# Two-layer hybrid trunk: gated FFNs, stick-breaking attention, retention, pooling, layer norm

A Trainium2 kernel in Tile, and a series of changes to it. Each change is traced through the code, then its result is given.

The kernel runs two layers over 304 token columns held transposed, with 1024 features as eight chunks of 128 partitions in the two tiles of `h`. Weights stream from DRAM through `wraw`, are split into high and low `F32R` parts by the scalar and vector engines, and `dense` issues three matmuls per weight tile into a PSUM tile. Attention, retention and normalisation are Python generators: `pump` steps up to two of them at each `dense`, `defer` and `tick` delay small jobs, and `start` and `advance` step the epilogues. Under `tc.manual_schedule()` the order is that of the code, and no line sets a semaphore: the framework derives the waits from the recorded tile accesses and gives slots out of pools such as `psa` (five banks) and `tmp`. The last `Norm` ends in `finish`, which normalises columns `META:T` of `h` and stores them to `y_d`.

## The inputs

The reference program's inputs, by name, type and shape:

~~~text
x_prompt: float32 [1, 256, 1024]
x_sample: float32 [1, 32, 1024]
cache_sb_k: float32 [2, 1, 512, 8, 128]
cache_sb_v: float32 [2, 1, 512, 8, 128]
state_ret: float32 [2, 1, 4, 128, 256]
state_pool: float32 [2, 1, 15, 1024]
meta_tokens: float32 [16, 1024]
w_in: float32 [2, 1024, 10240]
ret_norm_g: float32 [2, 4, 256]
pool_mix_w: float32 [2, 4, 256, 256]
pool_scale: float32 [2, 1024]
w_branch: float32 [2, 3, 1024, 1024]
w_out: float32 [2, 1024, 1024]
ffn1_up: float32 [2, 1024, 5632]
ffn1_down: float32 [2, 2816, 1024]
ffn2_up: float32 [2, 1024, 5632]
ffn2_down: float32 [2, 2816, 1024]
ln_g: float32 [2, 3, 1024]
ln_b: float32 [2, 3, 1024]
~~~

## The kernel

This version passes the check below.

~~~python
import math
from contextlib import ExitStack
import numpy as np
import concourse.bass as bass
import concourse.tile as tile
from concourse import mybir
from concourse._compat import with_exitstack
F32 = mybir.dt.float32
F32R = mybir.dt.float32r
AF = mybir.ActivationFunctionType
ALU = mybir.AluOpType
D = 1024
KD = 8
SEQ = 256
DEPTH = 2
SMP = 32
PAST = 512
META = 16
MP = META + SEQ
T = MP + SMP
HR = 4
DV = 256
HS = 8
POOLB = 15
DFF = 2816
KF = DFF // 128
EPS = 1e-5
ALPHA = (2 * DEPTH) ** 0.25
EPS_S = EPS / (ALPHA * ALPHA)
SCALE = 128.0 ** -0.5
TW = T + 2
UCHUNKS = 16
TPD = 8
NRAW = 5
AHEAD = 3
TPB = 8
NT_T = 16
LN_SET, SIG_SET = "natural_log_exp_and_others", "sigmoid_and_others"
NT_W = 7
def weight_tiles(l):
    out = []
    def chunk(name, pre, ks, n):
        for k in ks:
            out.append((name, pre, k, n))
    for j in range(KF):
        chunk("ffn1_up", (l,), range(KD), j)
        chunk("ffn1_up", (l,), range(KD), KF + j)
    for n in range(KD):
        chunk("ffn1_down", (l,), range(KF), n)
    for g in range(2):
        for base in (32, 40, 24):
            for i in range(4):
                chunk("w_in", (l,), range(KD), base + 4 * g + i)
    for n in range(24):
        chunk("w_in", (l,), range(KD), n)
    for n in range(KD):
        chunk("w_in", (l,), range(KD), 64 + n)
        chunk("w_branch", (l, 1), range(KD), n)
    for n in POOL_ORDER:
        chunk("w_in", (l,), range(KD), 48 + n)
    for n in range(KD):
        chunk("w_in", (l,), range(KD), 56 + n)
        chunk("w_branch", (l, 0), range(KD), n)
    for g in POOL_GROUPS:
        for n in range(2):
            chunk("pool_mix_w", (l, g), range(2), n)
    for n in range(KD):
        chunk("w_in", (l,), range(KD), 72 + n)
        chunk("w_branch", (l, 2), range(KD), n)
    for n in range(KD):
        chunk("w_out", (l,), range(KD), n)
    for j in range(KF):
        chunk("ffn2_up", (l,), range(KD), j)
        chunk("ffn2_up", (l,), range(KD), KF + j)
    for n in range(KD):
        chunk("ffn2_down", (l,), range(KF), n)
    return out
POOL_GROUPS = (3, 2, 1, 0)
POOL_ORDER = tuple(2 * g + i for g in POOL_GROUPS for i in range(2))
def tables():
    t = {}
    t["ident"] = np.eye(128, dtype=np.float32)
    t["ones"] = np.full((128, 128), 1.0 / 1024, np.float32)
    i = np.arange(128)
    low = (i[None, :] < i[:, None]).astype(np.float32)
    t["low"] = low
    d1 = np.zeros((128, 416), np.float32)
    d1[:, 16:144] = 1 - low
    d1[:, 288:416] = 1 - low
    t["d1p"] = d1
    r = np.arange(128) % 32
    c = np.arange(32)
    vn = (c[None, :] < r[:, None]).astype(np.float32)
    cm = np.arange(16)
    vm = ((cm[None, :] < r[:, None]) & (r[:, None] < 16)).astype(np.float32)
    vis = np.concatenate([vn, vm], 1)
    t["vis"] = vis
    d1s = np.zeros((128, 560), np.float32)
    d1s[:, 512:] = 1 - vis
    t["d1s"] = d1s
    half = 64
    inv = np.float32(10000.0) ** (-np.arange(half, dtype=np.float32) / np.float32(half))
    pos = np.concatenate([np.arange(MP), META + PAST + np.arange(SMP)]).astype(np.float32)
    ang = (inv[:, None].astype(np.float32) * pos[None, :]).astype(np.float32)
    cos = np.cos(ang).astype(np.float32)
    sin = np.sin(ang).astype(np.float32)
    cos2 = np.concatenate([cos, cos], 0)
    sin2 = np.concatenate([sin, -sin], 0)
    t["rot"] = np.stack([cos2, sin2], 1)
    lg = np.log1p(-np.exp(np.linspace(math.log(1.0 / 32), math.log(1.0 / 512), HR)))
    dec = np.zeros((128, HR, MP), np.float32)
    decc = np.zeros((128, HR, 48), np.float32)
    qsc = np.zeros((128, HR, SMP), np.float32)
    ksc = np.zeros((128, HR, 4), np.float32)
    m = np.arange(128)
    for h in range(HR):
        dl = np.arange(MP)[None, :] - m[:, None]
        dec[:, h] = np.where(dl >= 0, np.exp(lg[h] * np.maximum(dl, 0)), 0)
        dc = np.arange(48)[None, :] - np.arange(48)[:, None]
        same = (np.arange(48)[None, :] < 16) == (np.arange(48)[:, None] < 16)
        decc[:48, h] = np.where((dc >= 0) & same, np.exp(lg[h] * np.maximum(dc, 0)), 0)
        qsc[:, h] = np.exp(lg[h] * (np.arange(SMP) + 1.0))[None, :]
        ksc[:, h, 0] = np.exp(lg[h] * (MP - 1.0 - m))
        ksc[:, h, 1] = np.exp(lg[h] * (MP - 1.0 - 128 - m))
        ksc[:16, h, 2] = np.exp(lg[h] * (15.0 - np.arange(16)))
        ksc[16:48, h, 3] = np.exp(lg[h] * (31.0 - np.arange(32)))
    t["dec"], t["decc"], t["qsc"], t["ksc"] = dec, decc, qsc, ksc
    corr = np.ones((128, 4, 16), np.float32)
    for g in range(4):
        w = 2 ** (g + 1)
        corr[:, g] = (w / np.minimum(np.arange(16) + 1, w))[None, :]
    t["corr"] = corr
    t["eps"] = np.stack([np.full(128, EPS_S), np.full(128, EPS)], 1).astype(np.float32)
    return t, [float(np.exp(lg[h] * 32.0)) for h in range(HR)]
TABLES, GAMMA32 = tables()
TAB_OFF = {}
_o = 0
for _k, _v in TABLES.items():
    TAB_OFF[_k] = (_o, _v.shape[1:])
    _o += int(np.prod(_v.shape[1:]))
TAB_W = _o
VEC_RG, VEC_PS = 96, 112
VEC_W = 128
@with_exitstack
def trunk(ctx, tc, xT, wts, kc_d, vc_d, s0_d, sp_d, vec_d, tab_d, y_d, kv_d, ret_d, pool_d):
    nc = tc.nc
    PSUM = bass.MemoryType.PSUM
    const = ctx.enter_context(tc.tile_pool(name="const", bufs=1))
    quad = ctx.enter_context(tc.tile_pool(name="quad", bufs=21))
    wraw = ctx.enter_context(tc.tile_pool(name="wraw", bufs=NRAW))
    whl = ctx.enter_context(tc.tile_pool(name="whl", bufs=4))
    tmp = ctx.enter_context(tc.tile_pool(name="tmp", bufs=2))
    psd = ctx.enter_context(tc.tile_pool(name="psd", bufs=3, space=PSUM))
    psa = ctx.enter_context(tc.tile_pool(name="psa", bufs=5, space=PSUM))
    V, A, G, PE, SP = nc.vector, nc.scalar, nc.gpsimd, nc.tensor, nc.sync
    def newquad(name, dt=F32):
        return quad.tile([128, 4, TW], dt, tag="q", name=name)
    def pair(name):
        return [newquad(f"{name}{i}") for i in range(2)]
    def pair_r(name):
        return ([newquad(f"{name}h{i}", F32R) for i in range(2)],
                [newquad(f"{name}l{i}", F32R) for i in range(2)])
    def t304(name, dt=F32):
        return tmp.tile([128, T], dt, tag="t", name=name, bufs=NT_T)
    def t560(name):
        return tmp.tile([128, 560], F32, tag="w", name=name, bufs=NT_W)
    def pa():
        return psa.tile([128, 512], F32, tag="a", name="pa")
    def tt(e, out, a, b, op):
        e.tensor_tensor(out=out, in0=a, in1=b, op=op)
    def stt(e, out, a, s, b, op0, op1):
        e.scalar_tensor_tensor(out=out, in0=a, scalar=s, in1=b, op0=op0, op1=op1)
    def act(out, in_, f=AF.Copy, **kw):
        A.activation(out, in_, f, **kw)
    tab = const.tile([128, TAB_W], F32, name="tab")
    vec = const.tile([128, VEC_W], F32, name="vec")
    onesr = const.tile([128, 2, 128], F32R, name="onesr")
    def TB(k):
        o, s = TAB_OFF[k]
        ap = tab[:, o:o + int(np.prod(s))]
        if len(s) == 2:
            ap = ap.rearrange("p (a b) -> p a b", a=s[0])
        return ap
    ident = TB("ident")
    ntiles = wts.shape[0] * TPD
    raws, his, los = {}, {}, {}
    state = {"raw": 0, "blk": 0, "pos": 0}
    def fetch(i):
        if i < wts.shape[0]:
            raws[i] = wraw.tile([128, TPD * 128], F32, tag="raw", name="raw")
            SP.dma_start(out=raws[i], in_=wts[i])
    def prep_hi(b):
        if b * TPB < ntiles:
            hi = whl.tile([128, TPB * 128], F32R, tag="hi", name="whi", bufs=AHEAD + 2)
            act(hi, raws[b])
            his[b] = hi
    def prep_lo(b):
        if b * TPB < ntiles:
            lo = whl.tile([128, TPB * 128], F32R, tag="lo", name="wlo", bufs=AHEAD + 1)
            tt(V, lo, raws[b], his[b].bitcast(F32), ALU.subtract)
            los[b] = lo
            raws.pop(b)
            fetch(b + NRAW)
    def begin(h, hl):
        A.preload_act_table_set(SIG_SET)
        raws[0] = wraw.tile([128, TPD * 128], F32, tag="raw", name="raw")
        parts = ((0, 2), (2, 4), (4, 8))
        for a, b in parts:
            q = slice(a % 4, a % 4 + b - a)
            SP.dma_start(out=raws[0][:, a * 128:b * 128], in_=wts[0, :, a * 128:b * 128])
            SP.dma_start(out=h[a // 4][:, q, 0:T], in_=xT[a // 4, :, q])
        for i in range(1, NRAW):
            fetch(i)
        hi = whl.tile([128, TPB * 128], F32R, tag="hi", name="whi", bufs=AHEAD + 2)
        lo = whl.tile([128, TPB * 128], F32R, tag="lo", name="wlo", bufs=AHEAD + 1)
        for a, b in parts:
            p = slice(a * 128, b * 128)
            act(hi[:, p], raws[0][:, p])
            tt(V, lo[:, p], raws[0][:, p], hi[:, p].bitcast(F32), ALU.subtract)
            for n in range(a, b):
                split(hl[0][n // 4][:, n % 4, 0:T], hl[1][n // 4][:, n % 4, 0:T], h[n // 4][:, n % 4, 0:T])
        his[0], los[0] = hi, lo
        raws.pop(0)
        fetch(NRAW)
        prep_hi(1)
        state["blk"] = 1
    def wtile():
        p = state["pos"]
        state["pos"] += 1
        b = p // TPB
        while state["blk"] <= b + AHEAD:
            prep_hi(state["blk"] + 1)
            prep_lo(state["blk"])
            state["blk"] += 1
        his.pop(b - 1, None)
        los.pop(b - 1, None)
        hi, lo = his[b], los[b]
        o = (p % TPB) * 128
        return hi[:, o:o + 128], lo[:, o:o + 128]
    side = []
    def pump(n=2):
        for g in list(side[:n]):
            try:
                next(g)
            except StopIteration:
                side.remove(g)
    def drain():
        while side:
            pump(2)
    later = []
    def defer(n, fn):
        later.append([n, fn])
    def flush_later():
        for e in list(later):
            later.remove(e)
            e[1]()
    def tick():
        for e in list(later):
            e[0] -= 1
            if e[0] <= 0:
                later.remove(e)
                e[1]()
    stages = []
    def start(gen):
        try:
            next(gen)
            stages.append(gen)
        except StopIteration:
            pass
    def advance():
        for g in list(stages):
            try:
                next(g)
            except StopIteration:
                stages.remove(g)
    def settle():
        while stages:
            advance()
    def dense(xs, c0, c1=T, pool=None, nside=2):
        pump(nside)
        tick()
        ps = pa() if pool == "a" else psd.tile([128, 512], F32, tag="d", name="pd")
        n = len(xs)
        o = ps[:, c0:c1]
        for k, (xh, xl) in enumerate(xs):
            wh, wl = wtile()
            PE.matmul(o, wh, xh[:, c0:c1], start=(k == 0), stop=False)
            PE.matmul(o, wh, xl[:, c0:c1], start=False, stop=False)
            PE.matmul(o, wl, xh[:, c0:c1], start=False, stop=(k == n - 1))
        advance()
        return ps
    def hl_list(hl, n):
        return [(hl[0][k // 4][:, k % 4], hl[1][k // 4][:, k % 4]) for k in range(n)]
    def split(hi, lo, src, e=None):
        act(hi, src)
        tt(e or V, lo, src, hi.bitcast(F32), ALU.subtract)
    def rstd0(y, var, eps_i):
        act(y, var, AF.Ln, bias=TB("eps")[:, eps_i:eps_i + 1])
        act(y, y, AF.Exp, scale=-0.5)
    def rstd1(y, t, var, eps_i):
        tt(V, t, y, y, ALU.mult)
        stt(V, t, var, (EPS_S, EPS)[eps_i], t, ALU.add, ALU.mult)
        V.tensor_scalar(out=t, in0=t, scalar1=-0.5, scalar2=1.5, op0=ALU.mult, op1=ALU.add)
        tt(V, y, y, t, ALU.mult)
    def copy_to(dst, x, b):
        if b is None:
            act(dst, x)
        else:
            act(dst, x, AF.Identity, bias=b)
    def sigmoid_to(dst, x, b):
        if b is None:
            act(dst, x, AF.Sigmoid)
        else:
            act(dst, x, AF.Sigmoid, bias=b)
    def mul_to(dst, x, b, y):
        if b is None:
            tt(V, dst, y, x, ALU.mult)
        else:
            stt(V, dst, x, b, y, ALU.add, ALU.mult)
    def split_t(x):
        n = x.shape[-1]
        hi, lo = t304("st_hi", F32R)[:, 0:n], t304("st_lo", F32R)[:, 0:n]
        split(hi, lo, x)
        return hi, lo
    def mean(i, parts, c):
        p = pa()
        PE.matmul(p[:, c], onesr[:, i], parts[0], start=True, stop=False)
        PE.matmul(p[:, c], onesr[:, i], parts[1], start=False, stop=True)
        return p
    class Norm:
        def __init__(self, h, c0, gi, final=False):
            self.h, self.c0, self.gi, self.final = h, c0, gi, final
            self.c = slice(c0, T)
            self.gb = vec[:, gi * 16:gi * 16 + 16].rearrange("p (n t) -> p n t", t=2)
            self.s, self.q, self.ready = t304("lns"), t304("lnq"), False
            A.preload_act_table_set(LN_SET)
            self.pending, self.used = [], 0
            if not final:
                self.un = pair_r("un")
                for i in range(2):
                    gb = self.gb[:, 4 * i:4 * i + 4]
                    hi, lo = self.un[0][i][:, :, T:TW], self.un[1][i][:, :, T:TW]
                    act(hi, gb)
                    tt(V, lo, gb, hi.bitcast(F32), ALU.subtract)
        def r(self, n):
            return self.h[n // 4][:, n % 4, self.c]
        def chunk(self, n, ps, scale):
            c, r = self.c, self.r(n)
            stt(V, r, ps[:, c], scale, r, ALU.mult, ALU.add)
            if n == 1:
                self.s0 = t304("ln0", F32R)
                tt(G, self.s0[:, c], self.r(0), r, ALU.add)
            elif n == 2:
                p = pa()
                PE.matmul(p[:, c], onesr[:, 0], self.s0[:, c], start=True, stop=True)
                self.piv = t304("lnp")
                act(self.piv[:, c], p[:, c])
            elif n == 3:
                for i in range(4, KD):
                    tt(G, self.r(i), self.r(i), self.piv[:, c], ALU.subtract)
            for i in {3: (0, 1), 4: (2, 3, 4)}.get(n, (n,) if n > 4 else ()):
                start(self.centre(i))
        def centre(self, n):
            c, r = self.c, self.r(n)
            e = V if n >= 6 else G
            if n < 4:
                tt(V, r, r, self.piv[:, c], ALU.subtract)
            if not self.final:
                hi, lo, g = self.un[0][n // 4][:, n % 4, c], self.un[1][n // 4][:, n % 4, c], self.gb[:, n, 0:1]
                act(hi, r, AF.Copy, scale=g)
            sq = t304("sq") if n else self.q
            act(sq[:, c], r, AF.Square)
            if self.final and n == KD - 1:
                self.sq = sq
                return
            if n == 1:
                tt(e, self.s[:, c], self.r(0), r, ALU.add)
            elif n:
                tt(e, self.s[:, c], self.s[:, c], r, ALU.add)
            yield
            if not self.final:
                stt(V, lo, r, g, hi.bitcast(F32), ALU.mult, ALU.subtract)
            if n:
                tt(e, self.q[:, c], self.q[:, c], sq[:, c], ALU.add)
        def stats(self, p1, p2):
            c = self.c
            self.nm, self.var, self.rs, self.rt = t304("lnn"), t304("lnv"), t304("rs_y"), t304("rs_t")
            nm, v = self.nm[:, c], self.var[:, c]
            act(v, p1[:, c], AF.Square)
            V.tensor_scalar(out=nm, in0=p1[:, c], scalar1=-1.0, scalar2=None, op0=ALU.mult)
            tt(V, v, p2[:, c], v, ALU.subtract)
            rstd0(self.rs[:, c], v, 0)
            if not self.final:
                A.preload_act_table_set(SIG_SET)
        def newton(self):
            c = self.c
            rstd1(self.rs[:, c], self.rt[:, c], self.var[:, c], 0)
        def run(self):
            c = self.c
            parts = [split_t(x[:, c]) for x in (self.s, self.q)]
            yield
            self.stats(*[mean(1, p, c) for p in parts])
            yield
            self.newton()
            self.ready = True
            self.hl = pair_r("hn")
            yield
            yield
            for n in range(KD + 2):
                if n < KD:
                    self.scale(n)
                if 1 <= n <= KD:
                    r, gb = self.r(n - 1), self.gb[:, n - 1]
                    act(r, r, AF.Identity, scale=gb[:, 0:1], bias=gb[:, 1:2])
                    act(self.hl[0][(n - 1) // 4][:, (n - 1) % 4, self.c], r)
                if n >= 2:
                    i, j = (n - 2) // 4, (n - 2) % 4
                    hi, lo = self.hl[0][i][:, j, self.c], self.hl[1][i][:, j, self.c]
                    tt(V, lo, self.r(n - 2), hi.bitcast(F32), ALU.subtract)
                yield
        def scale(self, n):
            r = self.r(n)
            tt(G, r, r, self.nm[:, self.c], ALU.add)
            tt(G, r, r, self.rs[:, self.c], ALU.mult)
        def finish(self):
            c = self.c
            p1, p2 = pa(), pa()
            one = TB("ones")
            PE.matmul(p1[:, c], one, self.s[:, c], start=True, stop=False)
            PE.matmul(p2[:, c], one, self.q[:, c], start=True, stop=False)
            PE.matmul(p1[:, c], one, self.r(KD - 1), start=False, stop=True)
            PE.matmul(p2[:, c], one, self.sq[:, c], start=False, stop=True)
            self.stats(p1, p2)
            for n in range(KD):
                tt(G if n in (2, 5) else V, self.r(n), self.r(n), self.nm[:, c], ALU.add)
            self.newton()
            for n in range(KD):
                r, gb = self.r(n), self.gb[:, n]
                tt(G if n in (3, 5) else V, r, r, self.rs[:, c], ALU.mult)
                if n in (1, 6, 7):
                    V.tensor_scalar(out=r, in0=r, scalar1=gb[:, 0:1], scalar2=gb[:, 1:2], op0=ALU.mult, op1=ALU.add)
                else:
                    act(r, r, AF.Identity, scale=gb[:, 0:1], bias=gb[:, 1:2])
                if n % 2:
                    m = n % 4 - 1
                    SP.dma_start(out=y_d[n // 4, :, m:m + 2], in_=self.h[n // 4][:, m:m + 2, META:T])
        def value(self, ps, c0):
            c = slice(c0, T)
            cc = tmp.tile([128, 2], F32, tag="cc", name="cc", bufs=7)
            V.tensor_copy(cc, ps[:, T:TW])
            t = t304("un")
            stt(V, t[:, c], self.nm[:, c], cc[:, 0:1], ps[:, c], ALU.mult, ALU.add)
            tt(G, t[:, c], t[:, c], self.rs[:, c], ALU.mult)
            return t, cc[:, 1:2]
        def dense(self, c0, epi):
            i = self.used
            self.used += 1
            if i >= UCHUNKS:
                ps = dense(hl_list(self.hl, KD), c0)
                start(epi(ps, None))
                return
            ps = dense(hl_list(self.un, KD), c0, TW, pool="a" if i in (3, 4, 5) else None)
            if i == 0:
                self.gen = self.run()
                side.insert(0, self.gen)
            self.pending.append((ps, c0, epi))
            if i == UCHUNKS - 1:
                while self.gen in side:
                    pump(1)
            k = 0
            while self.ready and self.pending and (k < 2 or i == UCHUNKS - 1):
                p, o, e = self.pending.pop(0)
                start(e(*self.value(p, o)))
                k += 1
    class Plain:
        def __init__(self, hl):
            self.hl = hl
        def dense(self, c0, epi):
            start(epi(dense(hl_list(self.hl, KD), c0), None))
    def ffn(h, src, gi, c0, final):
        c = slice(c0, T)
        nq = (KF + 3) // 4
        sh = [newquad(f"sh{i}", F32R) for i in range(nq)]
        sl = [newquad(f"sl{i}", F32R) for i in range(nq)]
        def gate(box):
            def epi(x, b):
                sg = t304("sg")
                if b is not None:
                    yield
                sigmoid_to(sg[:, c], x[:, c], b)
                if b is not None:
                    yield
                mul_to(sg[:, c], x[:, c], b, sg[:, c])
                box.append(sg)
            return epi
        def up(box, j):
            def epi(x, b):
                if b is not None:
                    yield
                    yield
                sg = box.pop()
                mul_to(sg[:, c], x[:, c], b, sg[:, c])
                hi, lo = sh[j // 4][:, j % 4, c], sl[j // 4][:, j % 4, c]
                act(hi, sg[:, c])
                yield
                tt(G if b is None else V, lo, sg[:, c], hi.bitcast(F32), ALU.subtract)
            return epi
        for j in range(KF):
            box = []
            src.dense(c0, gate(box))
            src.dense(c0, up(box, j))
        settle()
        ss = [(sh[k // 4][:, k % 4], sl[k // 4][:, k % 4]) for k in range(KF)]
        nrm = Norm(h, c0, gi, final)
        for n in range(KD):
            pr = dense(ss, c0)
            nrm.chunk(n, pr, 0.5 / ALPHA)
        settle()
        return nrm
    def sb_load(l, g):
        kc = [newquad("kc") for _ in range(2)]
        vc = [newquad("vc") for _ in range(2)]
        for i in range(2):
            SP.dma_start(out=kc[i].rearrange("p a b -> p (a b)")[:, 0:1024], in_=kc_d[l, 2 * g + i])
            SP.dma_start(out=vc[i].rearrange("p a b -> p (a b)")[:, 0:1024], in_=vc_d[l, 2 * g + i])
        return kc, vc
    def flat(q):
        return q.rearrange("p a b -> p (a b)")
    def vt_of(vt, i):
        return flat(vt[i // 2])[:, (i % 2) * 512:(i % 2) * 512 + 512]
    def v_transposes(vs, i, vt):
        p = pa()
        src = vs[:, i]
        PE.transpose(p[:, 0:128], src[:, 16:144], ident)
        PE.transpose(p[:, 128:256], src[:, 144:272], ident)
        PE.transpose(p[0:32, 256:384], src[:, 0:32], ident)
        PE.transpose(p[0:32, 384:512], src[:, 272:304], ident)
        o = vt_of(vt, i)
        act(o[:, 0:256], p[:, 0:256])
        V.tensor_copy(o[0:32, 256:512], p[0:32, 256:512])
    def sb_sample(c0, ks, qs, kc, vc, vt, oh, ol):
        meta = c0 == 0
        W = 560 if meta else 544
        pz, pn = pa(), pa()
        for i in range(4):
            PE.matmul(pz[32 * i:32 * i + 32, :], qs[:, i, 272:304],
                      flat(kc[i // 2])[:, (i % 2) * 512:(i % 2) * 512 + 512], start=True, stop=True)
        for i in range(4):
            PE.matmul(pn[32 * i:32 * i + 32, 0:32], qs[:, i, 272:304], ks[:, i, 272:304], start=True, stop=True)
            if meta:
                PE.matmul(pn[32 * i:32 * i + 32, 32:48], qs[:, i, 0:32], ks[:, i, 0:16], start=True, stop=True)
        X = t560("X")
        Y = t560("Y")
        act(X[:, 0:512], pz, AF.Sigmoid, scale=-SCALE)
        act(X[:, 512:W], pn[:, 0:W - 512], AF.Sigmoid, scale=-SCALE)
        act(Y[:, 0:512], pz, AF.Sigmoid, scale=SCALE)
        act(Y[:, 512:W], pn[:, 0:W - 512], AF.Sigmoid, scale=SCALE)
        tt(G, Y[:, 512:W], Y[:, 512:W], TB("vis")[:, 0:W - 512], ALU.mult)
        rev = lambda a: a[:, W - 1::-1]
        V.tensor_tensor_scan(out=rev(X), data0=rev(X), data1=rev(TB("d1s")), initial=1.0,
                             op0=ALU.mult, op1=ALU.max)
        tt(V, Y[:, 0:W - 1], Y[:, 0:W - 1], X[:, 1:W], ALU.mult)
        yield
        p = pa()
        p2 = pa()
        for k in range(4):
            PE.transpose(p[:, k * 128:k * 128 + 128], Y[:, k * 128:k * 128 + 128], ident)
        PE.transpose(p2[0:32, 0:128], Y[:, 512:544], ident)
        if meta:
            PE.transpose(p2[0:16, 128:256], Y[:, 544:560], ident)
        wt = t560("swt")[:, 0:512]
        wn = t304("swn")
        act(wt, p)
        V.tensor_copy(wn[0:32, 0:128], p2[0:32, 0:128])
        if meta:
            V.tensor_copy(wn[0:16, 128:256], p2[0:16, 128:256])
        yield
        po = pa()
        for k in range(5):
            for i in range(4):
                r = slice(32 * i, 32 * i + 32)
                if k < 4:
                    w = wt[:, k * 128 + 32 * i:k * 128 + 32 * i + 32]
                    v = flat(vc[i // 2])[:, (i % 2) * 512 + k * 128:(i % 2) * 512 + k * 128 + 128]
                else:
                    w, v = wn[0:32, r], vt_of(vt, i)[0:32, 384:512]
                PE.matmul(po[r, 0:128], w, v, start=(k == 0), stop=(k == 4))
        n = 1
        if meta:
            n = 2
            for i in range(4):
                PE.matmul(po[32 * i:32 * i + 32, 128:256], wn[0:16, 128 + 32 * i:160 + 32 * i],
                          vt_of(vt, i)[0:16, 256:384], start=True, stop=True)
        ot = t304("ot")
        act(ot[:, 0:128 * n], po[:, 0:128 * n])
        yield
        yield
        p = pa()
        for k in range(n):
            PE.transpose(p[:, k * 128:k * 128 + 128], ot[:, k * 128:k * 128 + 128], ident)
        pov = p[:, 0:256].rearrange("p (a b c) -> p a b c", a=2, b=4)
        split(oh[:, :, 272:304], ol[:, :, 272:304], pov[:, 0])
        if meta:
            split(oh[:, :, 0:16], ol[:, :, 0:16], pov[:, 1, :, 0:16])
    def sb_prompt(ks, qs, vt, i, oh, ol):
        pz = pa()
        PE.matmul(pz[:, 0:144], qs[:, i, 16:144], ks[:, i, 0:144], start=True, stop=True)
        PE.matmul(pz[:, 144:416], qs[:, i, 144:272], ks[:, i, 0:272], start=True, stop=True)
        X = t560("X")
        Y = t560("Y")
        W = 416
        act(X[:, 0:W], pz[:, 0:W], AF.Sigmoid, scale=-SCALE)
        act(Y[:, 0:W], pz[:, 0:W], AF.Sigmoid, scale=SCALE)
        for o in (16, 288):
            tt(G, Y[:, o:o + 128], Y[:, o:o + 128], TB("low"), ALU.mult)
        rev = lambda a: a[:, W - 1::-1]
        V.tensor_tensor_scan(out=rev(X), data0=rev(X), data1=rev(TB("d1p")), initial=1.0,
                             op0=ALU.mult, op1=ALU.max)
        tt(V, Y[:, 0:W - 1], Y[:, 0:W - 1], X[:, 1:W], ALU.mult)
        yield
        p, p2 = pa(), pa()
        PE.transpose(p[:, 0:128], Y[:, 16:144], ident)
        PE.transpose(p[:, 128:256], Y[:, 160:288], ident)
        PE.transpose(p[:, 256:384], Y[:, 288:416], ident)
        PE.transpose(p2[0:16, 0:128], Y[:, 0:16], ident)
        PE.transpose(p2[0:16, 128:256], Y[:, 144:160], ident)
        wt = t560("wt")[:, 0:384]
        wm = t304("wm")[:, 0:256]
        act(wt, p[:, 0:384])
        V.tensor_copy(wm[0:16, :], p2[0:16, 0:256])
        yield
        po = pa()
        v = vt_of(vt, i)
        PE.matmul(po[:, 0:256], v[:, 0:128], wt[:, 0:256], start=True, stop=False)
        PE.matmul(po[:, 128:256], v[:, 128:256], wt[:, 256:384], start=False, stop=False)
        PE.matmul(po[:, 0:256], v[0:16, 256:384], wm[0:16, 0:256], start=False, stop=True)
        split(oh[:, i, 16:272], ol[:, i, 16:272], po[:, 0:256])
    def rotary(dst, c0, scale=None):
        def epi(ps, b):
            c = slice(c0, T)
            cos, sin = TB("rot")[:, 0, c], TB("rot")[:, 1, c]
            t = t304("rt")
            for o, a, r in ((dst[:, c], ps[:, c], cos), (t[0:64, c], ps[64:128, c], sin[64:128]),
                            (t[64:128, c], ps[0:64, c], sin[0:64])):
                if scale is None:
                    tt(V, o, a, r, ALU.mult)
                else:
                    stt(V, o, a, scale, r, ALU.mult, ALU.mult)
            tt(G, dst[:, c], dst[:, c], t[:, c], ALU.add)
            yield
        return epi
    def vr_transposes(vr, j, vt):
        p = pa()
        src = vr[j // 4][:, j % 4]
        PE.transpose(p[:, 0:128], src[:, 0:128], ident)
        PE.transpose(p[:, 128:256], src[:, 128:256], ident)
        PE.transpose(p[0:48, 256:384], src[:, 256:304], ident)
        o = flat(vt[j // 2])[:, 0:768].rearrange("p (a b) -> p a b", a=3)[:, :, (j % 2) * 128:(j % 2) * 128 + 128]
        act(o[:, 0:2], p[:, 0:256].rearrange("p (a b) -> p a b", a=2))
        V.tensor_copy(o[0:48, 2], p[0:48, 256:384])
    def ret_head(l, c0, h, qr, kr, vt, s0, od, var):
        vth = flat(vt[h])[:, 0:768].rearrange("p (a b) -> p a b", a=3)
        p = pa()
        q, k = qr[:, h], kr[:, h]
        PE.matmul(p[:, c0:272], k[:, 0:128], q[:, c0:272], start=True, stop=True)
        PE.matmul(p[:, 272:416], k[:, 128:256], q[:, 128:272], start=True, stop=True)
        PE.matmul(p[0:48, 416:464], k[:, 256:304], q[:, 256:304], start=True, stop=True)
        at = t560("at")
        dec = TB("dec")[:, h]
        tt(V, at[:, c0:272], p[:, c0:272], dec[:, c0:272], ALU.mult)
        tt(V, at[:, 272:416], p[:, 272:416], dec[:, 0:144], ALU.mult)
        tt(V, at[0:48, 416:464], p[0:48, 416:464], TB("decc")[0:48, h], ALU.mult)
        qd = tmp.tile([128, SMP], F32, tag="qd", name="qd")
        tt(G, qd, q[:, 272:304], TB("qsc")[:, h], ALU.mult)
        yield
        pk = pa()
        PE.transpose(pk[:, 0:128], k[:, 0:128], ident)
        PE.transpose(pk[:, 128:256], k[:, 128:256], ident)
        PE.transpose(pk[0:48, 256:384], k[:, 256:304], ident)
        kt = t560("kt")
        sc = TB("ksc")[:, h]
        V.tensor_scalar(out=kt[:, 0:128], in0=pk[:, 0:128], scalar1=sc[:, 0:1], scalar2=None, op0=ALU.mult)
        V.tensor_scalar(out=kt[:, 128:256], in0=pk[:, 128:256], scalar1=sc[:, 1:2], scalar2=None, op0=ALU.mult)
        V.tensor_scalar(out=kt[0:48, 256:384], in0=pk[0:48, 256:384], scalar1=sc[0:48, 2:3], scalar2=None, op0=ALU.mult)
        V.tensor_scalar(out=kt[0:48, 384:512], in0=pk[0:48, 256:384], scalar1=sc[0:48, 3:4], scalar2=None, op0=ALU.mult)
        o = od[h // 2]
        for e in range(2):
            po = pa()
            s = slice(128 * e, 128 * e + 128)
            PE.matmul(po[:, c0:272], vth[:, 0, s], at[:, c0:272], start=True, stop=False)
            PE.matmul(po[:, 272:304], flat(s0)[:, h * 256 + 128 * e:h * 256 + 128 * e + 128], qd,
                      start=False, stop=False)
            PE.matmul(po[:, 128:272], vth[:, 1, s], at[:, 272:416], start=False, stop=False)
            PE.matmul(po[:, 256:304], vth[0:48, 2, s], at[0:48, 416:464], start=False, stop=True)
            act(o[:, 2 * (h % 2) + e, c0:T], po[:, c0:T])
        c = slice(c0, T)
        o0, o1 = o[:, 2 * (h % 2), c], o[:, 2 * (h % 2) + 1, c]
        sm = t304("rsm")
        tt(V, sm[:, c], o0, o1, ALU.add)
        sm = split_t(sm[:, c])
        yield
        pst = pa()
        PE.matmul(pst[:, 0:256], kt[:, 0:128], vth[:, 0], start=True, stop=False)
        PE.matmul(pst[:, 0:256], kt[:, 128:256], vth[:, 1], start=False, stop=False)
        PE.matmul(pst[:, 0:256], kt[0:16, 256:384], vth[0:16, 2], start=False, stop=True)
        PE.matmul(pst[:, 256:512], kt[0:48, 384:512], vth[0:48, 2], start=True, stop=True)
        st = t560("st")[:, 0:512]
        act(st[:, 0:256], pst[:, 0:256])
        stt(V, st[:, 256:512], flat(s0)[:, h * 256:h * 256 + 256], GAMMA32[h], pst[:, 256:512],
            ALU.mult, ALU.add)
        G.dma_start(out=ret_d[l, h], in_=st)
        pm = mean(0, sm, c)
        tt(V, o0, o0, pm[:, c], ALU.subtract)
        tt(V, o1, o1, pm[:, c], ALU.subtract)
        s0q, s1q = t304("sq"), t304("sq")
        act(s0q[:, c], o0, AF.Square)
        act(s1q[:, c], o1, AF.Square)
        tt(G, s0q[:, c], s0q[:, c], s1q[:, c], ALU.add)
        yield
        sq = split_t(s0q[:, c])
        yield
        pv = mean(0, sq, c)
        act(var[:, h, c], pv[:, c])
    def ret_finish(c0, od, var, gs, oh, ol):
        c = slice(c0, T)
        y = newquad("rsy")
        t = newquad("rst")
        A.preload_act_table_set(LN_SET)
        rstd0(y[:, :, c], var[:, :, c], 1)
        A.preload_act_table_set(SIG_SET)
        yield
        for k in range(2):
            b = slice(2 * k, 2 * k + 2)
            rstd1(y[:, b, c], t[:, b, c], var[:, b, c], 1)
            yield
            last = None
            for j in [*range(4 * k, 4 * k + 4), None]:
                if j is not None:
                    o = od[j // 4][:, j % 4, c]
                    hi, lo = oh[j // 4][:, j % 4, c], ol[j // 4][:, j % 4, c]
                    tt(V, o, o, y[:, j // 2, c], ALU.mult)
                    tt(V, o, o, gs[j // 4][:, j % 4, c], ALU.mult)
                    act(hi, o)
                if last:
                    tt(V, last[0], last[1], last[2].bitcast(F32), ALU.subtract)
                last = (lo, o, hi)
                yield
    def inter(a, b):
        gens = [a, b]
        while gens:
            for g in list(gens):
                try:
                    next(g)
                except StopIteration:
                    gens.remove(g)
            yield
    def ret_all(l, c0, qr, kr, vtr, s0, od, var, gs, rh, rl):
        for k in range(2):
            yield from inter(*[ret_head(l, c0, 2 * k + i, qr, kr, vtr, s0, od, var) for i in range(2)])
        for i in range(2):
            rh.append(newquad("rh", F32R))
            rl.append(newquad("rl", F32R))
        yield from ret_finish(c0, od, var, gs, rh, rl)
    def pool_chunk(l, n, ps, sp, pl, ph, plo, np_, c0):
        g = n // 2
        w = 2 ** (g + 1)
        u = t560("pu")
        G.memset(u[:, 0:16], 0.0)
        act(u[:, 16:288], ps[:, 0:272])
        act(u[:, 304:336], ps[:, 272:304])
        G.tensor_copy(u[:, 288:304], sp[:, n])
        G.tensor_copy(np_[:, 0, n], u[:, 273:288])
        G.tensor_copy(np_[:, 1, n], u[:, 321:336])
        a = t560("pw0")
        b = t560("pw1")
        src, dsts, st = u, [a, b], 1
        lo = 0
        for k in range(g + 1):
            d = dsts[k % 2]
            lo2 = lo + st
            tt(G, d[:, lo2:336], src[:, lo2:336], src[:, lo2 - st:336 - st], ALU.add)
            src, st, lo = d, st * 2, lo2
        if c0 == 0:
            tt(G, src[:, 16:32], src[:, 16:32], TB("corr")[:, g], ALU.mult)
        pd = t304("pd")
        def rest():
            stt(V, pd[:, c0:272], src[:, 16 + c0:288], 1.0 / w, u[:, 16 + c0:288], ALU.mult, ALU.subtract)
            stt(V, pd[:, 272:304], src[:, 304:336], 1.0 / w, u[:, 304:336], ALU.mult, ALU.subtract)
            c = slice(c0, T)
            split(ph[n // 4][:, n % 4, c], plo[n // 4][:, n % 4, c], pd[:, c])
        defer(3, rest)
    def branch(b, hl, br, c0, mix, mhl):
        c = slice(c0, T)
        bs = hl_list(br, KD)
        def fin(n, gt, pp):
            m = mix[n // 4][:, n % 4, c]
            if b == 1:
                tt(V, m, gt[:, c], pp[:, c], ALU.mult)
                return
            tt(V, gt[:, c], gt[:, c], pp[:, c], ALU.mult)
            late = mhl is not None and n == KD - 1
            if not late:
                yield
            tt(V if late else G, m, m, gt[:, c], ALU.add)
            if mhl is not None:
                if not late:
                    yield
                hi, lo = mhl[0][n // 4][:, n % 4, c], mhl[1][n // 4][:, n % 4, c]
                act(hi, m)
                if not late:
                    yield
                tt(V, lo, m, hi.bitcast(F32), ALU.subtract)
        for n in range(KD):
            pg = dense(hl, c0)
            gt = t304("gt")
            act(gt[:, c], pg[:, c], AF.Sigmoid)
            start(fin(n, gt, dense(bs, c0)))
    with tc.manual_schedule():
        h, hl = pair("x"), pair_r("x")
        begin(h, hl)
        defer(6, lambda: SP.dma_start(out=vec, in_=vec_d))
        defer(9, lambda: SP.dma_start(out=tab, in_=tab_d))
        G.memset(onesr[:, 0].bitcast(F32), 1.0 / 256)
        G.memset(onesr[:, 1].bitcast(F32), 1.0 / 1024)
        src = Plain(hl)
        for l in range(DEPTH):
            last = l == DEPTH - 1
            c0 = META if last else 0
            c = slice(c0, T)
            nrm = ffn(h, src, l * 3, 0, False)
            oh, ol = [], []
            for g in range(2):
                kc, vc = sb_load(l, g)
                ks, vs, qs = newquad("ks"), newquad("vs"), newquad("qs")
                vt = [newquad("vt") for _ in range(2)]
                def k_epi(i, ks=ks, g=g):
                    def epi(x, b):
                        if b is not None:
                            yield
                        copy_to(ks[:, i, 0:T], x[:, 0:T], b)
                        if i == 3:
                            defer(3, lambda: SP.dma_start(out=kv_d[l, 0, g], in_=ks[:, :, 0:T]))
                    return epi
                def v_epi(i, vs=vs, vt=vt, g=g):
                    def epi(x, b):
                        if b is not None:
                            yield
                        copy_to(vs[:, i, 0:T], x[:, 0:T], b)
                        defer(2, lambda: v_transposes(vs, i, vt))
                        if i == 3:
                            defer(3, lambda: SP.dma_start(out=kv_d[l, 1, g], in_=vs[:, :, 0:T]))
                    return epi
                def q_epi(i, qs=qs):
                    def epi(x, b):
                        if b is not None:
                            yield
                        copy_to(qs[:, i, c], x[:, c], b)
                    return epi
                for i in range(4):
                    nrm.dense(0, k_epi(i))
                for i in range(4):
                    nrm.dense(0, v_epi(i))
                for i in range(4):
                    nrm.dense(c0, q_epi(i))
                oh.append(newquad("oh", F32R))
                ol.append(newquad("ol", F32R))
                def sb_tasks(g=g, ks=ks, qs=qs, kc=kc, vc=vc, vt=vt):
                    settle()
                    side.append(sb_sample(c0, ks, qs, kc, vc, vt, oh[g], ol[g]))
                    for i in range(4):
                        side.append(sb_prompt(ks, qs, vt, i, oh[g], ol[g]))
                defer(4 - 3 * g, sb_tasks)
            xs = hl_list(nrm.hl, KD)
            qr, kr = newquad("qr"), newquad("kr")
            for i in range(HR):
                nrm.dense(c0, rotary(qr[:, i], c0))
            for i in range(HR):
                nrm.dense(0, rotary(kr[:, i], 0, SCALE))
            vr = pair("vr")
            vtr = []
            s0 = newquad("s0")
            SP.dma_start(out=flat(s0)[:, 0:1024], in_=s0_d[l])
            for j in range(KD):
                p = dense(xs, 0)
                act(vr[j // 4][:, j % 4, 0:T], p[:, 0:T])
                if j % 2 == 0:
                    vtr.append(newquad("vtr"))
                defer(2, lambda j=j: vr_transposes(vr, j, vtr))
            gs = pair("gs")
            for j in range(KD):
                p = dense(xs, c0)
                sg = t304("sg")
                act(sg[:, c], p[:, c], AF.Sigmoid)
                rg = vec[:, VEC_RG + l * 8 + j:VEC_RG + l * 8 + j + 1]
                stt(V, gs[j // 4][:, j % 4, c], p[:, c], rg, sg[:, c], ALU.mult, ALU.mult)
            drain()
            od = pair("od")
            var = newquad("var")
            rh, rl = [], []
            side.append(ret_all(l, c0, qr, kr, vtr, s0, od, var, gs, rh, rl))
            mix = pair("mix")
            branch(1, xs, (oh, ol), c0, mix, None)
            settle()
            sp = tmp.tile([128, 8, 16], F32, tag="spool", name="spool", bufs=1)
            SP.dma_start(out=sp, in_=sp_d[l])
            np_ = tmp.tile([128, 2, 8, POOLB], F32, tag="npool", name="npool", bufs=1)
            ph, plo = pair_r("pl")
            for n in POOL_ORDER:
                p = dense(xs, 0)
                pool_chunk(l, n, p, sp, None, ph, plo, np_, c0)
            defer(4, lambda np_=np_: SP.dma_start(out=pool_d[l], in_=np_))
            drain()
            branch(0, xs, (rh, rl), c0, mix, None)
            oph, opl = pair_r("op")
            for g in POOL_GROUPS:
                ps2 = [(ph[(2 * g + k) // 4][:, (2 * g + k) % 4], plo[(2 * g + k) // 4][:, (2 * g + k) % 4])
                       for k in range(2)]
                for i in range(2):
                    n = 2 * g + i
                    p = dense(ps2, c0, pool="a" if i else None)
                    s = vec[:, VEC_PS + l * 8 + n:VEC_PS + l * 8 + n + 1]
                    hi, lo = oph[n // 4][:, n % 4, c], opl[n // 4][:, n % 4, c]
                    act(hi, p[:, c], AF.Copy, scale=s)
                    stt(V, lo, p[:, c], s, hi.bitcast(F32), ALU.mult, ALU.subtract)
            mhl = pair_r("mx")
            branch(2, xs, (oph, opl), c0, mix, mhl)
            settle()
            ms = hl_list(mhl, KD)
            nrm = Norm(h, c0, l * 3 + 1)
            for n in range(KD):
                p = dense(ms, c0)
                nrm.chunk(n, p, 1.0 / ALPHA)
            settle()
            src = ffn(h, nrm, l * 3 + 2, c0, last)
        flush_later()
        src.finish()
def kernel(**inputs):
    import concourse.bacc as bacc
    from concourse.bass_utils import run_bass_kernel_spmd
    a = {k: np.asarray(v) for k, v in inputs.items()}
    x = np.concatenate([a["meta_tokens"], a["x_prompt"][0], a["x_sample"][0]], 0)
    xT = x.T.reshape(2, 4, 128, T).transpose(0, 2, 1, 3)
    tiles = [t for l in range(DEPTH) for t in weight_tiles(l)]
    wts = np.empty((len(tiles) // TPD, 128, TPD, 128), np.float32)
    for i, (name, pre, k, n) in enumerate(tiles):
        wts[i // TPD, :, i % TPD] = a[name][pre][k * 128:k * 128 + 128, n * 128:n * 128 + 128]
    wts = wts.reshape(len(tiles) // TPD, 128, TPD * 128)
    kc = a["cache_sb_k"][:, 0].reshape(DEPTH, PAST, 4, 2, 128).transpose(0, 2, 4, 3, 1).reshape(DEPTH, 4, 128, 1024)
    vc = (a["cache_sb_v"][:, 0].reshape(DEPTH, 4, 128, 4, 2, 128).transpose(0, 3, 2, 4, 1, 5)
          .reshape(DEPTH, 4, 128, 1024))
    s0 = a["state_ret"][:, 0].transpose(0, 2, 1, 3).reshape(DEPTH, 128, HR * DV)
    sp = np.zeros((DEPTH, 128, 8, 16), np.float32)
    sp[:, :, :, 1:] = a["state_pool"][:, 0].reshape(DEPTH, POOLB, 8, 128).transpose(0, 3, 2, 1)
    lngb = np.stack([a["ln_g"].reshape(48, 128).T, a["ln_b"].reshape(48, 128).T], 2).reshape(128, 96)
    vec = np.concatenate([lngb,
                          a["ret_norm_g"].reshape(16, 128).T, a["pool_scale"].reshape(16, 128).T], 1)
    tab = np.concatenate([v.reshape(128, -1) for v in TABLES.values()], 1)
    arrays = {"xT": xT, "wts": wts, "kc": kc, "vc": vc, "s0": s0, "sp": sp, "vec": vec, "tab": tab}
    arrays = {"in_" + k: np.ascontiguousarray(v, dtype=v.dtype) for k, v in arrays.items()}
    outs = {"out_y": (2, 128, 4, T - META), "out_kv": (DEPTH, 2, 2, 128, 4, T),
            "out_ret": (DEPTH, HR, 128, 512), "out_pool": (DEPTH, 128, 2, 8, POOLB)}
    nc = bacc.Bacc("TRN2", target_bir_lowering=False, num_devices=1)
    args = [nc.dram_tensor(k, v.shape, mybir.dt.from_np(v.dtype), kind="ExternalInput").ap()
            for k, v in arrays.items()]
    args += [nc.dram_tensor(k, s, F32, kind="ExternalOutput").ap() for k, s in outs.items()]
    with tile.TileContext(nc) as tc:
        trunk(tc, *args)
    r = run_bass_kernel_spmd(nc, [arrays], core_ids=[0]).results[0]
    y = r["out_y"].transpose(3, 0, 2, 1).reshape(T - META, D)
    kv = r["out_kv"].transpose(1, 0, 5, 2, 4, 3).reshape(2, DEPTH, 1, T, HS, 128)
    ret = r["out_ret"].reshape(DEPTH, 1, HR, 128, 2, DV)
    pool = r["out_pool"].transpose(2, 0, 4, 3, 1).reshape(2, DEPTH, 1, POOLB, D)
    return tuple(np.ascontiguousarray(v) for v in (
        y[None, :SEQ], y[None, SEQ:], kv[0][:, :, :MP], kv[1][:, :, :MP], ret[..., 0, :], pool[0],
        kv[0][:, :, MP:], kv[1][:, :, MP:], ret[..., 1, :], pool[1]))
~~~

## The check

Each version is built for the chip and then run in the instruction-level simulator with its race detector on. The run must end, and the outputs must be finite and agree with the reference within bounds. A version can fail by a data race (a PSUM bank conflict among them), a semaphore race, a deadlock, NaN or inf, wrong values, a read of memory that it has not written, or a refusal by the build. The simulator fills memory that was never written with NaN and refuses most reads of bytes that still belong to an earlier tile. Tile gives a tile its slot at its first write; tiles of one tag take their slots in the order in which the code first writes them, while other ready work may be reordered; a deadlock over slots is found when the kernel is built.

## Change 1, to the kernel above

~~~diff
--- before.py
+++ after.py
@@ -441,9 +441,8 @@
                     V.tensor_scalar(out=r, in0=r, scalar1=gb[:, 0:1], scalar2=gb[:, 1:2], op0=ALU.mult, op1=ALU.add)
                 else:
                     act(r, r, AF.Identity, scale=gb[:, 0:1], bias=gb[:, 1:2])
-                if n % 2:
-                    m = n % 4 - 1
-                    SP.dma_start(out=y_d[n // 4, :, m:m + 2], in_=self.h[n // 4][:, m:m + 2, META:T])
+            for n in (0, 1, 2, 3, 4, 5, 6, 7):
+                SP.dma_start(out=y_d[n // 4, :, n % 4], in_=self.h[n // 4][:, n % 4, META:T])
         def value(self, ps, c0):
             c = slice(c0, T)
             cc = tmp.tile([128, 2], F32, tag="cc", name="cc", bufs=7)
~~~

The change takes the output stores out of the last loop of `finish` and issues eight of them after it, one per chunk `n`, in place of four that each carry two chunks. Two things are to be checked: whether each store reads its chunk of `self.h` only after that chunk's final scale and bias, and whether the eight stores together fill every element of `y_d` with matching shapes.

In the loop `for n in range(KD)` each chunk is multiplied by `self.rs` on the vector or GpSimd engine and then gets `gb` either from `V.tensor_scalar` (n in 1, 6, 7) or from `act(r, r, AF.Identity, ...)` (the other five). The eight stores stand after that loop, so all eight final writes are recorded before the first store is. Each store reads `self.h[n // 4][:, n % 4, META:T]`, the bytes that `self.r(n)` wrote, and the framework makes the DMA wait for that chunk's last writer. No line after `src.finish()` writes `h`, so nothing replaces the bytes while a store reads them.

`META` is 16 and `T` is 304, so a source is [128, 288]. `out_y` is (2, 128, 4, 288), and `y_d[n // 4, :, n % 4]` is also [128, 288]. For n from 0 to 7 the pair `(n // 4, n % 4)` takes each of the 2 x 4 positions once, which gives 8 x 36,864 = 294,912 elements, the whole output. The final norm has `c0 = META`, so every stored column was normalised.

Verdict: it passes the check.

Result: the version passed the check.

## Change 2, on top of change 1

~~~diff
--- before.py
+++ after.py
@@ -434,10 +434,10 @@
             for n in range(KD):
                 tt(G if n in (2, 5) else V, self.r(n), self.r(n), self.nm[:, c], ALU.add)
             self.newton()
-            for n in range(KD):
+            for n in (2, 0, 1, 5, 3, 4, 7, 6):
                 r, gb = self.r(n), self.gb[:, n]
-                tt(G if n in (3, 5) else V, r, r, self.rs[:, c], ALU.mult)
-                if n in (1, 6, 7):
+                tt(G if n in (2, 5, 7) else V, r, r, self.rs[:, c], ALU.mult)
+                if n in (1, 4, 6):
                     V.tensor_scalar(out=r, in0=r, scalar1=gb[:, 0:1], scalar2=gb[:, 1:2], op0=ALU.mult, op1=ALU.add)
                 else:
                     act(r, r, AF.Identity, scale=gb[:, 0:1], bias=gb[:, 1:2])
@@ -575,32 +575,23 @@
             V.tensor_copy(wn[0:16, 128:256], p2[0:16, 128:256])
         yield
         po = pa()
-        for k in range(5):
-            for i in range(4):
-                r = slice(32 * i, 32 * i + 32)
-                if k < 4:
-                    w = wt[:, k * 128 + 32 * i:k * 128 + 32 * i + 32]
-                    v = flat(vc[i // 2])[:, (i % 2) * 512 + k * 128:(i % 2) * 512 + k * 128 + 128]
-                else:
-                    w, v = wn[0:32, r], vt_of(vt, i)[0:32, 384:512]
-                PE.matmul(po[r, 0:128], w, v, start=(k == 0), stop=(k == 4))
-        n = 1
+        pov = po[:, 0:192].rearrange("p (a b) -> p a b", a=4)
+        for i in range(4):
+            cv = flat(vc[i // 2])[:, (i % 2) * 512:(i % 2) * 512 + 512]
+            o = pov[:, i, 0:32]
+            for k in range(4):
+                PE.matmul(o, cv[:, k * 128:k * 128 + 128], wt[:, k * 128 + 32 * i:k * 128 + 32 * i + 32],
+                          start=(k == 0), stop=False)
+            v = vt_of(vt, i)
+            PE.matmul(o, v[0:32, 384:512], wn[0:32, 32 * i:32 * i + 32], start=False, stop=True)
+            if meta:
+                PE.matmul(pov[:, i, 32:48], v[0:16, 256:384], wn[0:16, 128 + 32 * i:128 + 32 * i + 16],
+                          start=True, stop=True)
+            if i == 1:
+                yield
+        split(oh[:, :, 272:304], ol[:, :, 272:304], pov[:, :, 0:32])
         if meta:
-            n = 2
-            for i in range(4):
-                PE.matmul(po[32 * i:32 * i + 32, 128:256], wn[0:16, 128 + 32 * i:160 + 32 * i],
-                          vt_of(vt, i)[0:16, 256:384], start=True, stop=True)
-        ot = t304("ot")
-        act(ot[:, 0:128 * n], po[:, 0:128 * n])
-        yield
-        yield
-        p = pa()
-        for k in range(n):
-            PE.transpose(p[:, k * 128:k * 128 + 128], ot[:, k * 128:k * 128 + 128], ident)
-        pov = p[:, 0:256].rearrange("p (a b c) -> p a b c", a=2, b=4)
-        split(oh[:, :, 272:304], ol[:, :, 272:304], pov[:, 0])
-        if meta:
-            split(oh[:, :, 0:16], ol[:, :, 0:16], pov[:, 1, :, 0:16])
+            split(oh[:, :, 0:16], ol[:, :, 0:16], pov[:, :, 32:48])
     def sb_prompt(ks, qs, vt, i, oh, ol):
         pz = pa()
         PE.matmul(pz[:, 0:144], qs[:, i, 16:144], ks[:, i, 0:144], start=True, stop=True)
~~~

The change reorders the last loop of `finish` and reassigns its engines, and makes `sb_sample` compute its output already transposed in `po`, with one `yield` midway. Two things are to be checked: whether each accumulation group's finished sums survive the later `start=True` matmuls in the bank of `po`, and whether holding `po`, `wt` and `wn` across that `yield` leaves slots for the interleaved tasks.

`po` is one [128, 512] fp32 tile, a whole 2 KiB bank. Head `i` owns columns 48i to 48i+47: five matmuls accumulate `o` in the first 32, and only then does the meta matmul write the other 16. No group is open when the next `start=True` arrives. The PSUM page of the Trainium skill states that such a matmul clears the bank's written bits and leaves the data, so closed sums stay. The results are [128 dims, 32] and [128 dims, 16], the shapes `split` copies into `oh` and `ol`.

At `if i == 1: yield` the task holds one "a", one "w" and one "t" tile. Before it resumes, `pump` gives its partner one step, and an `sb_prompt` step opens at most two "a" tiles. A ticked `v_transposes` opens one and finishes reading it, so four of five slots suffice. With the partner's at most two live "w" tiles, three of seven are used. The "t" tag loses `ot`, previously held over two yields.

In `finish`, the new order names each chunk once, and all stores follow the loop.

Verdict: it passes the check.

Result: the version passed the check.

## Change 3, to the kernel above

~~~diff
--- before.py
+++ after.py
@@ -697,7 +697,6 @@
         o0, o1 = o[:, 2 * (h % 2), c], o[:, 2 * (h % 2) + 1, c]
         sm = t304("rsm")
         tt(V, sm[:, c], o0, o1, ALU.add)
-        sm = split_t(sm[:, c])
         yield
         pst = pa()
         PE.matmul(pst[:, 0:256], kt[:, 0:128], vth[:, 0], start=True, stop=False)
@@ -709,7 +708,8 @@
         stt(V, st[:, 256:512], flat(s0)[:, h * 256:h * 256 + 256], GAMMA32[h], pst[:, 256:512],
             ALU.mult, ALU.add)
         G.dma_start(out=ret_d[l, h], in_=st)
-        pm = mean(0, sm, c)
+        pm = pa()
+        PE.matmul(pm[:, c], TB("ones")[:, 0], sm[:, c], start=True, stop=True)
         tt(V, o0, o0, pm[:, c], ALU.subtract)
         tt(V, o1, o1, pm[:, c], ALU.subtract)
         s0q, s1q = t304("sq"), t304("sq")
~~~

The change drops the high/low split of `sm` in `ret_head` and forms the mean `pm` with one fp32 matmul against `TB("ones")[:, 0]`. Two things are to be checked: whether `TB("ones")[:, 0]` is a stationary operand that yields all 128 partitions of `pm[:, c]`, and whether the constant it holds averages over the `DV` values of a head.

`TB` returns `tab[:, o:o + int(np.prod(s))]` and rearranges it only when `len(s) == 2`. The table "ones" is built as `np.full((128, 128), 1.0 / 1024, np.float32)`, so its `s` is `(128,)` and `TB("ones")` is a [128, 128] block. The added `[:, 0]` then keeps a single column: one value per partition. As the stationary operand it has a free size of 1. The TensorE matmul page of the Trainium skill gives the result as `lhsT.T @ rhs`, so this product has one output partition, while `pm[:, c]` names 128. The two sizes do not agree, and the build stops at this `PE.matmul` when the first `ret_head` reaches its third step.

The value is a second fault. `sm` is `o0` plus `o1`, so a sum over 128 partitions covers 256 values, which is `DV`. A weight of 1/1024 gives a quarter of their mean, and `tt(V, o0, o0, pm[:, c], ALU.subtract)` would leave the head off centre. The shape is met first, because it is tested while the instruction is created, before any number is computed.

Verdict: the build refuses it.

Result: the version was refused by the build.

~~~text
AssertionError: matmul output partition dimension mismatch: expected 1 (lhsT free dimension), but got 128
  line 244, in pump: next(g)
  line 759, in ret_all: yield from inter(*[ret_head(l, c0, 2 * k + i, qr, kr, vtr, s0, od, var) for i in range(2)])
  line 753, in inter: next(g)
  line 712, in ret_head: PE.matmul(pm[:, c], TB("ones")[:, 0], sm[:, c], start=True, stop=True)
~~~
